# A change to a kernel

A Trainium2 kernel in Tile. Each change is traced through the code before it is run; then its result is given, and at the end why.

## The inputs

From the reference program:

~~~python
D_MODEL = 1024
BATCH = 1
SEQ = 2048
DEPTH = 1
CHUNK = 64
D_S5 = D_MODEL // 2
D_RWKV = D_MODEL - D_S5
S5_GROUP = 16
S5_GROUPS = D_S5 // S5_GROUP
S5_STATE = 64
RWKV_HEAD = 64
RWKV_HEADS = D_RWKV // RWKV_HEAD
W_RANK = 64
A_RANK = 64
G_RANK = 128
N_RW_COLS = 3 * D_RWKV + W_RANK + A_RANK + G_RANK
N_PROJ = D_S5 + N_RW_COLS
D_FF = 4 * D_MODEL
RMS_EPS = 1e-6
GN_EPS = 64e-5
DT_MIN = 1e-3
DT_MAX = 1e-1
kernel_name = "hymba_s5_rwkv7_sandwich_block"
_first_inputs = setup_inputs
_narrow_inputs = setup_inputs
~~~

The reference program's inputs, by name, type and shape:

~~~text
x: float32 [1, 2048, 1024]
g_pre_mix: float32 [1, 1024]
w_in: float32 [1, 1024, 2304]
s5_lam_re: float32 [1, 32, 64]
s5_lam_im: float32 [1, 32, 64]
s5_log_dt: float32 [1, 32]
s5_b_re: float32 [1, 32, 64, 16]
s5_b_im: float32 [1, 32, 64, 16]
s5_c_re: float32 [1, 32, 16, 64]
s5_c_im: float32 [1, 32, 16, 64]
s5_d: float32 [1, 512]
s5_w_glu: float32 [1, 512, 512]
s5_b_glu: float32 [1, 512]
rw_mu: float32 [1, 1792]
rw_w0: float32 [1, 512]
rw_w_up: float32 [1, 64, 512]
rw_a0: float32 [1, 512]
rw_a_up: float32 [1, 64, 512]
rw_g_up: float32 [1, 128, 512]
rw_k_k: float32 [1, 512]
rw_k_a: float32 [1, 512]
rw_r_k: float32 [1, 8, 64]
rw_gn_w: float32 [1, 512]
rw_gn_b: float32 [1, 512]
w_out: float32 [1, 1024, 1024]
g_post_mix: float32 [1, 1024]
g_pre_mlp: float32 [1, 1024]
w_ff_up: float32 [1, 1024, 4096]
w_ff_down: float32 [1, 4096, 1024]
g_post_mlp: float32 [1, 1024]
~~~

## The kernel

This version passes the check below. Parts that the changes do not touch are left out, as marked.

~~~python
import collections
import heapq
import math
from contextlib import ExitStack
import numpy as np
import concourse.bass as bass
import concourse.tile as tile
from concourse import mybir
F32 = mybir.dt.float32
F32R = mybir.dt.float32r
I32 = mybir.dt.int32
AF = mybir.ActivationFunctionType
ALU = mybir.AluOpType
AX = mybir.AxisListType
PSUM = bass.MemoryType.PSUM
DRAM = bass.MemoryType.DRAM
SEQ, DM, DFF = 2048, 1024, 4096
BLK = 512
# ... lines 19 to 30 left out
NPAR = _o
# ... lines 32 to 44 left out
def constants():
    c = np.zeros((128, NCON), np.float32)
    p = np.arange(128)
    def put(n, v):
        o, w = CO[n]
        c[:, o:o + w] = v
# ... lines 51 to 65 left out
    put("kc", kc)
# ... lines 67 to 71 left out
class Engine:
    def __init__(self, chip, name, eng):
        self.chip, self.name, self.eng = chip, name, eng
    def __getattr__(self, op):
        def f(*args, **kw):
            outs, ins = [], []
            for i, v in enumerate(args):
                if isinstance(v, bass.AP):
                    (ins if i else outs).append(v)
            for k, v in kw.items():
                if isinstance(v, bass.AP):
                    (outs if k in ("out", "accum_out") else ins).append(v)
            if self.chip.peek is not None:
                self.chip.peek.append((self.name, outs, ins))
                return
            getattr(self.eng, op)(*args, **kw)
            self.chip.count(self.name, op, outs, ins, kw)
        return f
class Chip:
    def __init__(self, nc):
        self.nc, self.peek = nc, None
        self.free, self.ready, self.used = collections.defaultdict(float), {}, {}
        for n in ("tensor", "vector", "scalar", "gpsimd", "sync"):
# ... lines 95 to 101 stand in the diff
        if e == "tensor":
# ... lines 103 to 109 stand in the diff
            two = psum or op not in ("tensor_scalar", "tensor_copy", "memset")
            return 66 + (1.04 if two else 0.53) * n
        if e == "scalar":
            return (50 if psum else 93) + 0.835 * n + 90 * isinstance(kw.get("bias", kw.get("scale")), bass.AP)
        if e == "gpsimd":
            return 150.0 * n if kw.get("op") == ALU.pow else 70 + 2.26 * n
        return 470
# ... lines 117 to 119 left out
    def needy(self, margin):
        t = self.free["tensor"]
        k = int(t / self.TICK)
        need = (self.WARM - self.cols[k]) * (0.42 if self.cols[k - 1] >= self.WARM else 0.84)
        left = (k + 1) * self.TICK - t
        return 0 < need and left - margin < need <= left
    def pe(self, t, d, op, outs, ins, kw):
        x = ins[0] if op == "transpose" else kw["rhs"]
        n = x.shape[0] / 128 * (x.free_size() if x.dtype == F32R else (2 if op == "transpose" else 4) * outs[0].free_size())
# ... lines 129 to 143 left out
    def count(self, e, op, outs, ins, kw):
        t = self.free[e]
        for x in ins + outs:
            if x.name in self.ready:
                r, w = self.ready[x.name]
                if e != "sync" or w != "sync" or x in ins:
                    r += self.delay(e, w)
                    t = max(t, r)
        for x in outs:
            old = self.old.pop(x.name, None)
            for r, w in (self.used.get(x.name, (0, e)), self.used.get(old, (0, e)), self.ready.get(old, (0, e))):
# ... lines 155 to 160 stand in the diff
            n = outs[0].nbytes
            self.dma = max(self.dma, t + 1150) + (n() if callable(n) else n) / 357
            end = self.dma + 780
        for x in ins:
            if x.name not in self.used or self.used[x.name][0] < end:
                self.used[x.name] = (end, e)
        for x in outs:
            self.ready[x.name] = (max(end, self.ready.get(x.name, (0,))[0]), e)
        if e != "sync":
            self.last = max(self.last, end)
D, NL, SR, TR, GR = 4, 2, 6, 14, 3
B1, B2 = 388.68856151740107, 3001.992325578925
ORDER, ORDER0 = 'ugkrv', 'krugv'
# ... lines 174 to 183 stand in the diff
        kw = {} if space is None else {"space": space}
        return (ctx or self.ctx).enter_context(self.tc.tile_pool(name=name, bufs=bufs, **kw))
    def tt(self, *shape, ring="t", spare=0):
        pool, bufs, width, live = self.rings[ring]
        while True:
            busy = set()
            for e in self.eq:
# ... lines 191 to 194 left out
            if len(live) < bufs - spare:
                break
# ... lines 197 to 207 left out
    def take(self, *shape):
# ... lines 209 to 212 left out
        raise RuntimeError("no room")
    def close(self, *xs):
        for x in xs:
            self.closed.add(x.name)
    def t(self, pool, shape, tag, dt=F32, bufs=None):
        kw = {} if bufs is None else {"bufs": bufs}
        x = pool.tile(list(shape), dt, tag=tag, name=tag, **kw)
        self.reuse(x, pool, tag, bufs or pool.bufs)
        return x
    def reuse(self, x, pool, tag, n):
# ... lines 223 to 225 left out
        q.append(x.name)
    def setup(self):
        nc, a = self.nc, self.a
        self.cp = self.pool("const")
        self.wp = self.pool("w", 3)
        self.ap = self.pool("act", 8)
        self.dr = self.pool("dram", space=DRAM)
# ... lines 233 to 237 left out
        par = self.t(self.cp, [128, NPAR], "par")
        self.par = lambda n, j=0: par[:, PCOL[n] + j:PCOL[n] + j + 1]
        self.parw = lambda n, w: par[:, PCOL[n]:PCOL[n] + w]
        self.loads = [(con, a["con"]), (par, a["par"])]
        self.rstd2 = self.t(self.cp, [128, 16], "rstd2")
        self.hT = self.t(self.dr, [DM, SEQ], "hT")
        self.yT = self.t(self.dr, [512, SEQ], "yT")
        self.uT = self.t(self.dr, [512, 8, SEQ // 8], "uT")
# ... lines 246 to 252 stand in the diff
        self.s5c = self.t(self.dr, [16, 128, 2, 256], "s5c")
        self.s5k = self.t(self.cp, [128, 7, 32], "s5k")
        self.s5d = self.t(self.cp, [16, 32], "s5d")
    def derived(self):
# ... lines 257 to 260 left out
        for n, src, w, m, b in (("omu", "mu", 14, -1.0, 1.0), ("w0h", "w0", 4, 0.5, 0.0), ("a0h", "a0", 4, 0.5, 0.0),
                                ("kah", "ka", 4, 0.5, 0.0), ("ka1", "ka", 4, -0.5, 1.0), ("bgh", "bglu", 4, 0.5, 0.0)):
            self.der[n] = d[:, o:o + w]
            steps.append((self.der[n], self.parw(src, w), m, b))
            o += w
        raws = []
        for n in ("wa_up", "g_up"):
            raw = self.t(self.ep, [128, BLK], "xc_", bufs=2).rearrange("p (a b) -> p a b", b=128)
            nc.sync.dma_start(out=raw, in_=a[n].rearrange("p (a b) -> p a b", b=128))
            raws.append(raw)
# ... lines 271 to 274 left out
        yield self.par("mu")
# ... lines 276 to 278 left out
        yield raws[0]
        for x, o in ((wh, 0), (ah, 64)):
            y, lo = raws[0][o:o + 64], wal[o:o + 64]
            nc.scalar.copy(x[0:64], y)
            nc.scalar.copy(x[64:128], y)
            nc.vector.tensor_tensor(out=lo, in0=y, in1=x[o:o + 64].bitcast(F32), op=ALU.subtract)
            yield
        yield raws[1]
# ... lines 287 to 293 stand in the diff
        ops, nc.peek = nc.peek, None
# ... lines 295 to 301 stand in the diff
                yield flag
    def fire(self, *flags):
        for flag in flags:
            self.done[flag] = self.nc.last
    def bank(self, tag, shape=(128, BLK), flag=None):
        ring, pool, n = self.banks[tag]
        while len(ring) == n and not self.done.get(ring[0], 1e12) <= self.now:
# ... lines 309 to 311 left out
        ring.append(flag)
        return self.t(pool, shape, tag)
    def elem(self):
# ... lines 315 to 321 stand in the diff
                t = nc.free[e]
                for x in own:
                    if x in nc.ready:
# ... lines 325 to 330 stand in the diff
            pi |= ins
            po |= outs
        return best
    def merge(self, streams):
        nc = self.nc
        t0 = max(nc.free.values()) if self.kept else 0.0
        h = self.kept + [[g, t0, i, None] for i, g in enumerate(streams)]
        while any(x not in self.kept for x in h) or self.eq:
            r = [x for x in h if x[3] is None]
            b = BURST if nc.needy(MARGIN) else 0.0
            x = min(r, key=lambda x: (x[1] - (b if x[0].__name__ in DENSE else 0.0)
                                      + OFFSETS.get(x[0].__name__, 0.0), x[2])) if r else None
            e = self.elem()
# ... lines 344 to 349 stand in the diff
                    self.fire(flag)
            elif x is None:
                raise RuntimeError([(y[0].__name__, y[3]) for y in h])
            else:
                g = x[0]
                nc.last = self.now = x[1]
# ... lines 356 to 362 left out
                if v is None:
                    x[1] = nc.last + (0 if g.__name__ in ("preps", "toks", "gramss") else SLACK)
                elif isinstance(v, float):
                    x[1] = nc.last + v
                elif v == "poll":
                    x[1] += 50
                    if x[1] > max(nc.free.values()) + 1e5:
                        raise RuntimeError([(y[0].__name__, y[3]) for y in h])
                elif v == "vector":
                    x[1] = max(x[1], nc.free[v])
                elif isinstance(v, bass.AP):
                    x[1] = max(x[1], nc.ready[v.name][0])
                elif v in self.done:
                    x[1] = max(nc.last, self.done[v] + SLACK)
                else:
                    x[3] = v
                    x[1] = nc.last
# ... lines 380 to 383 left out
    def split(self, hi, lo, src, scale=None, eng=None):
        nc = self.nc
        if scale is None:
            nc.scalar.activation(out=hi, in_=src, func=AF.Copy)
            (eng or nc.vector).tensor_tensor(out=lo, in0=src, in1=hi.bitcast(F32), op=ALU.subtract)
        else:
            nc.scalar.activation(out=hi, in_=src, func=AF.Copy, scale=scale)
# ... lines 391 to 416 stand in the diff
        nc = self.nc
        for i in range(nw):
            yield from self.need(("ws", self.wi))
            whi, wlo = self.whl.pop(self.wi)
            for k in range(4):
                if first is not None:
                    yield from self.need(first + (4 * i + k,))
                x = act[4 * i + k]
                f, l = i == 0 and k == 0, i == nw - 1 and k == 3
                nc.tensor.matmul(ps, lhsT=whi[:, k], rhs=x[0], start=f, stop=False)
                yield
                nc.tensor.matmul(ps, lhsT=whi[:, k], rhs=x[1], start=False, stop=False)
                yield
                nc.tensor.matmul(ps, lhsT=wlo[:, k], rhs=x[0], start=False, stop=l)
                if flag:
                    self.fire(flag + (4 * i + k,))
                if k == 3:
                    self.fire(("wu", self.wi))
                    self.wi += 1
# ... lines 436 to 442 left out
    def bcast(self, r4, flag, o=None):
        nc = self.nc
        ps = yield from self.bank("gr", flag=flag)
        for tt in range(4):
            dg = self.t(self.sm, [128, 128], "diag", bufs=2 if self.dyn else 1)
# ... lines 448 to 456 left out
    def phase1(self, blocks=NB):
        nc, a = self.nc, self.a
        cx = ExitStack()
        with cx:
# ... lines 461 to 464 left out
            self.pmm = self.pool("pmm", 2, PSUM, cx)
            self.pgr = self.pool("pgr", GR, PSUM, cx)
            self.ppo = self.pool("ppo", 1, PSUM, cx)
            self.pcu = self.pool("pcu", 2, PSUM, cx)
# ... lines 469 to 471 left out
            self.look, self.dyn = 12, False
# ... lines 473 to 478 left out
            h = self.t(p1, [128, 768], "sub")
            self.g16 = h.rearrange("p (n t) -> p n t", t=48)
            self.sub = [h[0:64, 256 * i:256 * i + 256].rearrange("p (a b) -> p a b", b=16) for i in range(3)]
            self.yc = self.t(p1, [128, 16, 32], "yc")
            self.st = [self.t(p1, [128, 2, 64], f"st{j}") for j in range(2)]
            order = []
            for b in range(blocks):
                order += [16, 17]
                for j in range(4):
                    order += [{"k": 8, "r": 4, "u": 0, "v": 12}[o] + j for o in (ORDER if b or j else ORDER0) if o in "kruv"]
            self.rb = {}
            self.lanes = [(self.t(p1, [128, 4, 256], f"lm{i}"), self.t(p1, [128, 2, 256], f"lt{i}")) for i in range(NL)]
            self.xs = [self.take(128, BLK) for _ in range(8)]
            for k, x in enumerate(self.xs):
                nc.sync.dma_start(out=x, in_=a["xT"][k * 128:(k + 1) * 128, 0:BLK])
            for x, src in self.loads:
                nc.sync.dma_start(out=x, in_=src)
# ... lines 496 to 504 stand in the diff
                self.wl += (glu + out[0::2] if b + 1 < NB else out)
# ... lines 506 to 512 stand in the diff
                        self.s5_tables(), self.s5_lane(0), self.s5_lane(1), self.s5_lane(2), self.s5_lane(3), self.rwouts(), self.zfirst()])
    def chains(self):
        for u in self.units:
# ... lines 516 to 525 left out
    def inputs(self):
        yield from self.first()
# ... lines 528 to 531 left out
    def first(self):
# ... lines 533 to 556 left out
        act = self.nact = []
        for k in range(8):
            x = xs[k]
# ... lines 560 to 566 stand in the diff
            yield "vector"
    def toks(self):
        for u in self.units:
# ... lines 570 to 600 left out
    def act_split(self, b):
# ... lines 602 to 605 left out
        def load(k):
            xs[k] = self.t(self.ep, [128, BLK], "xc_", bufs=2)
            nc.sync.dma_start(out=xs[k], in_=a["xT"][k * 128:(k + 1) * 128, t0:t0 + BLK])
        load(0)
        load(1)
        for k in range(8):
            yield from self.need(("act", b - 1, k))
            xc = xs.pop(k)
            yield xc
            nc.vector.scalar_tensor_tensor(out=xc, in0=xc, scalar=self.par("gpm", k), in1=self.rb[b],
# ... lines 616 to 622 stand in the diff
            self.fire(("in", b, k))
            yield "vector"
    def proj(self, flag, last=None, first=None):
        ps = yield from self.bank("mm", flag=flag)
        yield from self.product(ps, self.act, 2, last, first)
        return ps
    def shifted(self, ps, m, flag=None):
# ... lines 630 to 632 left out
        t1 = yield from self.tt(128, BLK)
        mu = self.par("mu", i)
        def f1():
            nc.scalar.activation(out=t1, in_=ps, func=AF.Copy, scale=self.der["omu"][:, i:i + 1])
        def f2():
            nc.vector.scalar_tensor_tensor(out=o[:, 1:], in0=ps[:, :BLK - 1], scalar=mu, in1=t1[:, 1:],
                                           op0=ALU.mult, op1=ALU.add)
            nc.vector.scalar_tensor_tensor(out=o[:, 0:1], in0=self.carry[:, i:i + 1], scalar=mu, in1=t1[:, 0:1],
                                           op0=ALU.mult, op1=ALU.add)
            nc.vector.tensor_copy(self.carry[:, i:i + 1], ps[:, BLK - 1:BLK])
        self.later(f1)
        self.later(f2, flag)
        self.close(t1)
        return o
    def rank_up(self, n, x, j, ps):
        mm, (whi, wlo) = self.nc.tensor.matmul, self.lora[n]
        if n == "g":
            for i, (w, y) in enumerate(((whi, x[0]), (wlo, x[0]), (whi, x[1]))):
                mm(ps, lhsT=w[:, j], rhs=y, start=i == 0, stop=i == 2)
        else:
            mm(ps, lhsT=whi[:, j], rhs=x, start=True, stop=False)
            mm(ps, lhsT=wlo[:, j], rhs=x[0:64] if n == "w" else x[64:128], start=False, stop=True)
    def block(self):
        nc, L = self.nc, self.later
        yield from self.need(("in", self.ub, 0))
        self.act = self.nact
        ps = yield from self.proj(("xwa", self.ub), first=("in", self.ub))
        xwa = yield from self.shifted(ps, 16, ("xwa", self.ub))
        self.wa = (self.t(self.ep, [128, BLK], "wahi", F32R), self.t(self.ep, [128, BLK], "walo", F32R))
        L(lambda: nc.scalar.activation(out=xwa[0:64], in_=xwa[0:64], func=AF.Tanh))
        for x, y, h, l in zip(self.wa, (xwa[0:64], xwa[64:128]), (0, 64), (64, 0)):
            hi, lo = x[h:h + 64], x[l:l + 64]
            L(lambda y=y, hi=hi: nc.scalar.copy(hi, y))
            L(lambda y=y, hi=hi, lo=lo: nc.vector.tensor_tensor(out=lo, in0=y, in1=hi.bitcast(F32), op=ALU.subtract),
              ("wa", self.ub) if h else None)
        self.close(xwa)
        ps = yield from self.proj(("xg0", self.ub))
        xg = yield from self.shifted(ps, 17, ("xg0", self.ub))
        self.xg = (self.t(self.ep, [128, BLK], "ghi", F32R), self.t(self.ep, [128, BLK], "glo", F32R))
        L(lambda: nc.scalar.activation(out=xg, in_=xg, func=AF.Tanh, scale=0.5))
        L(lambda: nc.vector.tensor_scalar(out=xg, in0=xg, scalar1=0.5, scalar2=0.5, op0=ALU.mult, op1=ALU.add))
        L(lambda: self.split(*self.xg, xg), ("xg", self.ub))
        self.close(xg)
    def tok_be(self, u):
# ... lines 677 to 681 left out
        for q in range(2):
            bet.append(self.t(self.up, [128, 4, 128], "bet", bufs=D))
# ... lines 684 to 690 left out
    def prep(self, u):
        nc, L = self.nc, self.later
        ep, up = self.ep, self.up
        b, j, s = u["b"], u["j"], u["s"]
        self.ub = b
        ch = lambda x: x.rearrange("p (c t) -> p c t", c=8)
        fl = lambda x: x.rearrange("p c t -> p (c t)")
        gr = lambda flag: self.bank("gr", flag=(flag, s))
        if j == 0:
            yield from self.block()
        yield from self.need(("wa", b))
        th = yield from self.tt(128, BLK)
        w = yield from self.tt(128, BLK)
        ta = yield from self.tt(128, BLK)
        psw = yield from gr("th")
        self.rank_up("w", self.wa[0], j, psw)
# ... lines 707 to 711 left out
        self.rank_up("a", self.wa[1], j, psa)
# ... lines 713 to 823 left out
    def grams(self, u):
        nc, L, up = self.nc, self.later, self.up
# ... lines 826 to 833 left out
        wr, lb, at = u["wr"], u["lb"], u["at"] = [], [], []
# ... lines 835 to 913 left out
    def inverse(self, u):
        nc, ep, s = self.nc, self.ep, u["s"]
        yield from self.need(("yd", s))
        at, yd, yc, g16, half = u["at"], u["yd"], self.yc, self.g16, self.half[u["j"] % 2]
# ... lines 918 to 928 left out
        def transpose(n):
            xc = self.t(ep, [128, 16, 32], "xc")
# ... lines 931 to 935 left out
        xc = transpose(128)
# ... lines 937 to 958 left out
        xc = transpose(96)
# ... lines 960 to 1072 left out
    def s5_params(self):
# ... lines 1074 to 1079 left out
        R = [m.rearrange("p a b -> p (a b)")[:, 512 * i:512 * i + 512] for m, _ in self.lanes for i in range(2)]
# ... lines 1081 to 1090 left out
        def par(*gs):
            gs = list(gs)
            while gs:
                for g in list(gs):
                    try:
                        next(g)
                    except StopIteration:
                        gs.remove(g)
                yield
# ... lines 1100 to 1213 left out
        put = lambda e, t: nc.sync.dma_start(out=pd[:, e], in_=t)
# ... lines 1215 to 1224 left out
        def factors():
# ... lines 1226 to 1249 left out
            x1, x2, t1, t2 = R[4:8]
# ... lines 1251 to 1502 left out
    def rwouts(self):
        nc = self.nc
        yield from self.need(*(("act", self.blocks - 1, k) for k in range(8)))
        A = [(self.t(self.ap, [128, BLK], "ahi", F32R), self.t(self.ap, [128, BLK], "alo", F32R)) for _ in range(4)]
        L = self.later
        for b in range(NB - 1):
            yield from self.need(*(("yT", 4 * b + j) for j in range(4)))
            for k in range(4):
# ... lines 1511 to 1513 left out
                L(lambda y=y, hi=hi: nc.scalar.activation(out=hi, in_=y, func=AF.Copy))
                L(lambda y=y, hi=hi, lo=lo: nc.vector.tensor_tensor(out=lo, in0=y, in1=hi.bitcast(F32), op=ALU.subtract),
                  ("rwi", b, k))
                self.close(y)
            for m in range(8):
                ps = yield from self.bank("mm", flag=("rwo", b, m))
                yield from self.product(ps, A, 1, first=("rwi", b))
# ... lines 1521 to 1524 left out
    def phase2(self):
        nc = self.nc
        cx = ExitStack()
        with cx:
            self.sm = self.pool("small2", 2, ctx=cx)
            self.look, self.dyn = 40, True
            self.rings = {"t": (self.pool("tmp2", 73, ctx=cx), 73, 512, set())}
            pmm = self.pool("pmm2", 6, PSUM, cx)
            pgr = self.pool("pgr2", 2, PSUM, cx)
# ... lines 1534 to 1540 stand in the diff
            self.fraw, self.fop = {}, {}
            self.plan()
            self.merge([self.dense(), self.posts(), self.hns(), self.finals(), self.rwin(), self.s5in(),
                        self.f_loads(), self.f_combine(), self.x_loads(), self.x_splits()])
    def hl(self):
        x = yield from self.tt(128, BLK)
        y = yield from self.tt(128, BLK)
        return x, y
    def zfirst(self):
        self.zact, self.z2 = ([[] for _ in range(NB)] for _ in range(2))
# ... lines 1551 to 1555 left out
    def s5in(self):
        for b in range(1, NB):
            if b >= 2:
                yield from self.need(("go", b - 2))
            for k in range(4):
                hi, lo = yield from self.hl()
                yield from self.zin(b, k, hi.bitcast(F32R), lo.bitcast(F32R))
    def zin(self, b, k, hi, lo):
        nc, L = self.nc, self.later
# ... lines 1565 to 1583 left out
        nc, L = self.nc, self.later
# ... lines 1585 to 1603 left out
        for hf in range(2):
            for fg in range(16):
                yield from self.ffup(hf, fg)
        for hf in range(2):
# ... lines 1608 to 1612 left out
    def glu(self, b):
        nc, L = self.nc, self.later
# ... lines 1615 to 1646 left out
        nc, L = self.nc, self.later
# ... lines 1648 to 1684 left out
    def posts(self):
        nc, L = self.nc, self.later
        for b in range(NB):
# ... lines 1688 to 1690 left out
            for m in range(8):
                x = yield from self.tt(128, BLK)
                nc.sync.dma_start(out=x, in_=self.a["xT"][128 * m:128 * m + 128, cols])
                xs.append(x)
# ... lines 1695 to 1697 left out
            yield from self.tsum(ss, ("ms", b), r4)
            rb = yield from self.bcast(r4, ("mb", b))
            sq = yield from self.hl()
            for m in range(8):
                x, h, q = xs[m], self.mix[b][m], ss if m == 0 else sq[m % 2]
                L(lambda h=h, m=m, rb=rb: nc.vector.scalar_tensor_tensor(out=h, in0=h, scalar=self.par("gpost", m), in1=rb,
# ... lines 1704 to 1714 left out
            yield from self.tsum(ss, ("hs", b), self.rstd2[:, 4 * b:4 * b + 4])
            self.close(ss, *sq)
            self.fire(("h", b))
# ... lines 1718 to 1723 stand in the diff
        for hf in range(2):
            rb = []
            for tb in range(2):
# ... lines 1727 to 1729 left out
                rb.append((yield from self.bcast(self.rstd2[:, 4 * b:4 * b + 4], ("hb", b), o)))
            for k in range(4):
# ... lines 1732 to 1734 left out
                for kk in (k, 4 + k):
                    for tb in range(2):
                        b = 2 * hf + tb
                        yield from self.need(("hw", b, kk))
# ... lines 1739 to 1789 stand in the diff
        for i, (src, at, room, name, fixed) in enumerate(self.feed):
            yield from self.need(src)
            if room:
                yield from self.need(room)
            if i >= 6:
                yield from self.need(("xs", i - 6))
            if fixed:
# ... lines 1797 to 1819 stand in the diff
            if i:
                yield from self.need(("fc", i - 1))
            x = {}
            for n in ("A21", "A22", "A11", "A12"):
                if n in ("A21", "A11"):
                    if i == 0:
                        yield from self.need(("ws", len(self.wl) - 1))
                    x[n] = self.t(self.wp, [128, 4, 128], "raw")
                else:
                    x[n] = yield from self.tt(128, 4, 128)
                nc.sync.dma_start(out=x[n], in_=s[("A11", "A12", "A21", "A22").index(n)])
# ... lines 1831 to 1833 left out
    def f_combine(self):
        nc = self.nc
        yield from self.need(("wu", len(self.wl) - 1))
        n = 0
        for i in range(len(self.sets)):
            x = {}
            for b in ("A21", "A22", "A11", "A12"):
                yield from self.need(("fl", i, b))
                x[b] = self.fraw.pop(("w", i, b))
# ... lines 1843 to 1848 left out
                if b == "A11":
                    break
            for name, _, _ in self.SEQ:
# ... lines 1852 to 1858 stand in the diff
                if name == "S2":
                    x["S2"] = yield from self.tt(128, 4, 128)
                    nc.vector.tensor_tensor(out=x["S2"], in0=x["S1"], in1=x["A11"], op=ALU.subtract)
                    yield
                elif name == "S3":
                    x["S3"] = x["A21"]
                    nc.vector.tensor_tensor(out=x["S3"], in0=x["A11"], in1=x["A21"], op=ALU.subtract)
                    self.fire(("fc", i))
                    yield
                elif name == "A12":
                    yield from self.need(("fl", i, "A12"))
                    x["A12"] = self.fraw.pop(("w", i, "A12"))
                elif name == "S4":
                    x["S4"] = x["S2"]
                    nc.vector.tensor_tensor(out=x["S4"], in0=x["A12"], in1=x["S2"], op=ALU.subtract)
                    self.close(x["A12"])
                    yield
                src = x[name]
                yield src
                self.split(hi, lo, src, eng=self.either())
                if name in ("S1", "A22", "S4"):
                    self.close(src)
# ... lines 1881 to 1884 left out
    def mms(self, ps, w, x, first, last):
        nc = self.nc
        nc.tensor.matmul(ps, lhsT=w[0], rhs=x[0], start=first, stop=False, skip_group_check=True)
# ... lines 1888 to 1899 left out
    def ffup(self, hf, fg):
        nc, L = self.nc, self.later
# ... lines 1902 to 1904 left out
        for j, (_, _, bn) in enumerate(self.SEQ):
# ... lines 1906 to 1916 left out
            if fg == 15:
                for k in range(4):
                    x = self.fop.pop(("x", hf, j, k))
                    if 4 * j + k >= 8:
                        self.close(*x)
                self.fire(("xu", hf, j))
# ... lines 1923 to 1934 left out
            else:
# ... lines 1936 to 1939 left out
                else:
                    L(lambda r=r, m=m, p=ps: add(r, m, p), ("bk", s, bn))
                    L(lambda r=r: nc.scalar.activation(out=r, in_=r, func=AF.Relu))
# ... lines 1943 to 1950 stand in the diff
        acc = self.acc[hf]
        first, last = g == 0, g == 7
        into = {0: "16", 1: "16", 2: "75", 3: "75", 4: "11", 5: "74", 6: "53"}
        for e in range(2):
# ... lines 1955 to 1957 left out
            for j, (_, _, bn) in enumerate(self.SEQ):
                if j < 4:
                    bank[bn] = yield from self.bank("mm", flag=("bk", s, bn))
# ... lines 1961 to 1968 left out
                if mp == 3:
                    for i in range(2):
                        n = f0 + 2 * j + i
                        x = self.fop.pop(("f", n))
                        if n % self.NFEED >= 8:
# ... lines 1974 to 1977 left out
                flag = ("mid" if j in (0, 2, 3) else "bk", s, bn)
                if first and j not in (1, 3):
                    a = acc[mp, into[j]] = yield from self.tt(128, BLK)
                    L(lambda a=a, p=ps: nc.scalar.copy(a, p), flag)
# ... lines 1982 to 1993 left out
    def fsum(self, hf, m, tb, y, end):
        nc, L = self.nc, self.later
# ... lines 1996 to 2001 left out
        else:
            end = end and m == 7 - tb
# ... lines 2004 to 2006 left out
        nc, L = self.nc, self.later
        for hf in range(2):
# ... lines 2009 to 2044 left out
def host_inputs(I):
# ... lines 2046 to 2054 left out
    o["w_in"] = tiles(I["w_in"][0], 8)
    o["w_glu"] = tiles(I["s5_w_glu"][0], 4)
    o["w_out"] = tiles(I["w_out"][0], 8)
# ... lines 2058 to 2067 left out
    two = lambda x, y: np.concatenate([x, y], 0)
# ... lines 2069 to 2092 left out
~~~

## The check

Each version is built for the chip and then run in the instruction-level simulator with its race detector on. The run must end, and the outputs must be finite and agree with the reference within bounds. A version can fail by a data race, a semaphore race, a deadlock, NaN or inf, wrong values, a read of memory that it has not written, or a refusal by the build. The simulator fills memory that was never written with NaN and refuses most reads of bytes that still belong to an earlier tile. Tile gives a tile its slot at its first write; tiles of one tag take their slots in the order in which the code first writes them, while other ready work may be reordered; a deadlock over slots is found when the kernel is built. The race detector takes semaphore waits and drains, with what follows from them, as order. Queue order serves between TensorE's matmuls and transposes, except in the row-tile case below; on another engine it does not order a compute instruction's write after an earlier compute instruction's read, whatever the distance. It also counts as data races, when nothing orders them, two engines on one PSUM bank and 32-partition quadrant, reads included; two matmuls from different row tiles of one tiling mode into one bank and quadrant; and two Pool instructions in which different Q7 cores both read or both write the same 16 partitions, the cores being counted from each operand's start partition. A wait on an engine's compute instruction covers its earlier compute instructions. Most reads of SBUF or PSUM bytes last written under another tensor's name are refused, padding included.

## Change 1, to the kernel above

~~~diff
--- before.py
+++ after.py
@@ -95,7 +95,20 @@
             setattr(self, n, Engine(self, n, getattr(nc, n)))
         self.old, self.dma = {}, 0.0
         self.last, self.cols = 0.0, collections.defaultdict(float)
-        self.pass_ = 0.42
+        self.held = []
+    def claim(self, t, d, take=True):
+        self.held = [h for h in self.held if h[1] > self.last - 5000]
+        for a, b in self.held:
+            if t + d <= a:
+                break
+            t = max(t, b)
+        if take:
+            self.held.append((t, t + d))
+            self.held.sort()
+        return t
+    def shares(self, e, op, ins):
+        n = sum(x.space != PSUM and x.free_size() > 1 for x in ins)
+        return e == "gpsimd" and n > 0 or e == "vector" and (n > 1 or n == len(ins) == 1 and op in ("tensor_scalar", "tensor_copy"))
     def price(self, e, op, outs, ins, kw):
         n = max(x.free_size() for x in outs[:1] + ins)
         psum = any(x.space == PSUM for x in ins)
@@ -103,7 +116,7 @@
             if op == "transpose":
                 return 0.84 * outs[0].free_size()
             n = kw["rhs"].free_size()
-            return self.pass_ * n if kw["rhs"].dtype == F32R else 1.68 * max(n, kw["lhsT"].free_size())
+            return 0.455 * n if kw["rhs"].dtype == F32R else 1.68 * max(n, kw["lhsT"].free_size())
         if e == "vector":
             if op == "reciprocal":
                 return 70 + 6.25 * n
@@ -155,6 +168,8 @@
                 r = r if w == e else r + self.delay(e, w)
                 t = max(t, r)
         d = self.price(e, op, outs, ins, kw)
+        if self.shares(e, op, ins):
+            t = self.claim(t, d)
         end = self.pe(t, d, op, outs, ins, kw) if e == "tensor" else t + d
         self.free[e] = end
         if e == "sync":
@@ -174,10 +189,12 @@
 SLACK, BURST, MARGIN = 199, 3017.2141520289756, 218
 DENSE = ('preps', 'rwouts')
 OFFSETS = {'s5_tables': -42, 's5_params': -636, 'norms': 352, 'inputs': -39, 'finals': 189, 'rwouts': -897, 'substitutes': -68, 'dense': -786, 'posts': -468, 'hns': 688, 's5_lane': 899, 'chains': -22, 'zfirst': 166, 'inverses': 214, 's5_setup': 208, 'toks': 77, 'gramss': -173}
+KEPT = ("w_in", "heads")
 class K:
     def __init__(self, tc, a, out):
         self.tc, self.nc, self.a, self.out = tc, Chip(tc.nc), a, out
         self.ctx = ExitStack()
+        self.urgent = 0
         self.eq, self.done, self.closed, self.slots = [], {}, set(), {}
         self.kept = [[self.w_loads(), 0.0, 5.3, None], [self.w_splits(), 0.0, 5.6, None]]
     def pool(self, name, bufs=1, space=None, ctx=None):
@@ -246,7 +263,7 @@
         self.sT = self.t(self.dr, [512, 8, SEQ // 8], "sT")
         self.mixT = [self.t(self.dr, [DM, BLK], f"mixT{b}") for b in range(NB - 1)]
         self.xT = [self.t(self.dr, [7, 4, 128, BLK], f"xT{i}") for i in range(2)]
-        self.fT = [self.t(self.dr, [16, 7, 128, BLK], f"fT{i}") for i in range(2)]
+        self.fT = [self.t(self.dr, [16, 7, 2, 128, BLK], f"fT{i}") for i in range(2)]
         self.pd = self.t(self.dr, [128, 9, 512], "pd")
         self.tz = [self.t(self.dr, [2, 128, 128], f"tz{i}") for i in range(4)]
         self.s5m = self.t(self.dr, [16, 128, 4, 256], "s5m")
@@ -287,7 +304,7 @@
         self.split(gh, gl, raws[1])
         nc.scalar.copy(bd, self.con("bd"))
         self.fire("lora")
-    def later(self, f, flag=None, first=False):
+    def later(self, f, flag=None, first=False, urgent=False):
         nc = self.nc
         nc.peek = []
         f()
@@ -295,7 +312,14 @@
         ins, outs = ({x.name for o in ops for x in o[i]} for i in (2, 1))
         own = {x.name for x in ops[0][2]} | {x.name for x in ops[0][1]}
         soon = first or any(x.space == PSUM for x in ops[0][2])
-        self.eq.append((f, flag, ops[0][0], ins, outs, own, soon))
+        e, o, x = ops[0]
+        d = nc.price(e, "tensor_tensor", o, x, {}) if nc.shares(e, "tensor_tensor", x) else 0
+        step = (f, flag, e, ins, outs, own, soon or urgent, d)
+        if urgent:
+            self.eq.insert(self.urgent, step)
+            self.urgent += 1
+        else:
+            self.eq.append(step)
     def need(self, *flags):
         for flag in flags:
             if flag not in self.done or self.done[flag] > self.now:
@@ -315,7 +339,7 @@
         nc = self.nc
         best = None
         pi, po = set(), set()
-        for i, (f, flag, e, ins, outs, own, soon) in enumerate(self.eq):
+        for i, (f, flag, e, ins, outs, own, soon, d) in enumerate(self.eq):
             if i == self.look:
                 break
             if not (ins & po or outs & pi or outs & po):
@@ -325,6 +349,8 @@
                         t = max(t, nc.ready[x][0] + nc.delay(e, nc.ready[x][1]))
                     if x in outs and x in nc.used and nc.used[x][1] != e:
                         t = max(t, nc.used[x][0] + nc.delay(e, nc.used[x][1]))
+                if d:
+                    t = nc.claim(t, d, False)
                 p = t - soon * (B2 if self.dyn else B1)
                 if best is None or p < best[2]:
                     best = (t, i, p)
@@ -344,6 +370,7 @@
             if e and (x is None or e[0] <= x[1]):
                 f, flag = self.eq[e[1]][:2]
                 del self.eq[e[1]]
+                self.urgent -= e[1] < self.urgent
                 nc.last = e[0]
                 f()
                 if flag:
@@ -391,26 +418,46 @@
             nc.vector.scalar_tensor_tensor(out=lo, in0=src, scalar=scale, in1=hi.bitcast(F32),
                                            op0=ALU.mult, op1=ALU.subtract)
     def w_loads(self):
-        for i, src in enumerate(self.wl):
-            if i >= 3:
-                yield from self.need(("ws", i - 3))
-            raw = self.t(self.wp, [128, 4, 128], "raw")
-            self.nc.sync.dma_start(out=raw, in_=src)
-            self.wraw[i] = raw
+        raws = []
+        for i, (key, src) in enumerate(self.wl):
+            d = self.wkept.get(key)
+            if d:
+                yield from self.need(("wk", key))
+                if i >= 3:
+                    yield from self.need(("wu", i - 3))
+                yield from self.need(("wa", i - 1))
+                w = self.t(self.wp, [128, 2, 4, 128], "whl", F32R)
+                self.fire(("wa", i))
+                self.nc.sync.dma_start(out=w.bitcast(F32), in_=d)
+            else:
+                if len(raws) >= 3:
+                    yield from self.need(("ws", raws[-3]))
+                raws.append(i)
+                w = self.t(self.wp, [128, 4, 128], "raw")
+                self.nc.sync.dma_start(out=w, in_=src)
+            self.wraw[i] = w, d
             self.fire(("wd", i))
             yield
     def w_splits(self):
-        for i in range(len(self.wl)):
+        last = {key: i for i, (key, _) in enumerate(self.wl)}
+        for i, (key, _) in enumerate(self.wl):
             yield from self.need(("wd", i))
-            if i >= 3:
-                yield from self.need(("wu", i - 3))
-            raw = self.wraw.pop(i)
-            yield raw
-            hi = self.t(self.wp, [128, 4, 128], "whi", F32R)
-            lo = self.t(self.wp, [128, 4, 128], "wlo", F32R)
-            v, g = self.nc.free["vector"], self.nc.free["gpsimd"]
-            self.split(hi, lo, raw, eng=self.nc.vector if self.dyn and v < g + 300 else self.nc.gpsimd)
-            self.whl[i] = (hi, lo)
+            w, d = self.wraw.pop(i)
+            if not d:
+                if i >= 3:
+                    yield from self.need(("wu", i - 3))
+                raw = w
+                yield raw
+                w = self.t(self.wp, [128, 2, 4, 128], "whl", F32R)
+                self.fire(("wa", i))
+                self.split(w[:, 0], w[:, 1], raw, eng=self.either())
+                if i < last[key] and key[0] in KEPT:
+                    d = self.wkept[key] = self.t(self.dr, [128, 2, 4, 128], "%s%d_%d" % key)
+                    self.nc.sync.dma_start(out=d, in_=w.bitcast(F32))
+                    self.fire(("wk", key))
+            else:
+                yield w
+            self.whl[i] = w[:, 0], w[:, 1]
             self.fire(("ws", i))
             yield
     def product(self, ps, act, nw, flag=None, first=None):
@@ -496,9 +543,11 @@
             for x in self.half + [self.g16, self.yc] + self.st:
                 nc.gpsimd.memset(x, 0.0)
             two = lambda w, ms: [w[m][:, 4 * i:4 * i + 4] for m in ms for i in range(2)]
-            self.wl = two(a["w_in"], order)
-            glu = [a["w_glu"][m] for m in range(4)]
-            out = two(a["w_out"], range(8))
+            keyed = lambda n, ms: [((n, m, i), a[n][m][:, 4 * i:4 * i + 4]) for m in ms for i in range(2)]
+            self.wl = keyed("w_in", order)
+            glu = [(("w_glu", m, 0), a["w_glu"][m]) for m in range(4)]
+            out = keyed("w_out", range(8))
+            out[1::2] = [(("heads", m, 1), x) for m, (_, x) in enumerate(out[1::2])]
             self.wl += out[1::2] * (NB - 1)
             self.wl += glu
             for b in range(NB):
@@ -506,7 +555,7 @@
             up = [[w for m in (2 * fg, 2 * fg + 1) for w in two(a["w_up"], (m,))] for fg in range(16)]
             down = [[a["w_down"][g, q, i] for i in range(4)] for g in range(8) for q in range(2)]
             self.sets = up + up + down + down
-            self.wi, self.wraw, self.whl = 0, {}, {}
+            self.wi, self.wraw, self.whl, self.wkept = 0, {}, {}, {}
             self.units = [dict(b=b, j=j, s=4 * b + j) for b in range(blocks) for j in range(4)]
             self.blocks = blocks
             self.merge([self.derived(), self.chains(), self.norms(), self.inverses(), self.substitutes(), self.toks(), self.inputs(), self.gramss(), self.preps(), self.s5_params(), self.s5_setup(),
@@ -560,7 +609,7 @@
             nc.vector.scalar_tensor_tensor(out=x, in0=x, scalar=self.par("gpm", k), in1=self.rb[0], op0=ALU.mult, op1=ALU.mult)
             hi = self.t(self.ap, [128, BLK], "ahi", F32R)
             lo = self.t(self.ap, [128, BLK], "alo", F32R)
-            self.split(hi, lo, x, eng=nc.gpsimd if k % 2 else nc.vector)
+            self.split(hi, lo, x, eng=self.either())
             act.append((hi, lo))
             self.close(x)
             self.fire(("in", 0, k))
@@ -616,7 +665,7 @@
                                            op0=ALU.mult, op1=ALU.mult)
             hi = self.t(self.ap, [128, BLK], "ahi", F32R)
             lo = self.t(self.ap, [128, BLK], "alo", F32R)
-            self.split(hi, lo, xc, eng=nc.gpsimd if k % 2 else nc.vector)
+            self.split(hi, lo, xc, eng=self.either())
             act.append((hi, lo))
             if k < 6:
                 load(k + 2)
@@ -1534,7 +1583,6 @@
             self.banks = {"mm": (collections.deque(), pmm, 6), "gr": (collections.deque(), pgr, 2)}
             self.mhalf = self.t(self.sm, [128, 8], "mhalf", bufs=1)
             nc.vector.memset(self.mhalf, -0.5)
-            nc.pass_ = 0.455
             self.yact, self.mix, self.mixs = ([[] for _ in range(NB)] for _ in range(3))
             self.hs = [None] * NB
             self.acc, self.fs, self.ys = [{}, {}], {}, [{}, {}]
@@ -1718,6 +1766,7 @@
     SEQ = (("A11", "B11", "a"), ("S2", "T2", "b"), ("S3", "T3", "c"), ("S1", "T1", "d"),
            ("A12", "B21", "a"), ("A22", "T4", "c"), ("S4", "B22", "d"))
     NOPS, NFEED = 8, 21
+    EARLY = (0, 1, 2, 4, 6)
     def hns(self):
         nc, L = self.nc, self.later
         at = {b: i for i, (_, b, _) in enumerate(self.SEQ)}
@@ -1739,51 +1788,58 @@
                         y = yield from self.tt(128, BLK)
                         nc.sync.dma_start(out=y, in_=self.hT[128 * kk:128 * kk + 128, BLK * b:BLK * b + BLK])
                         L(lambda y=y, kk=kk, r=rb[tb]: nc.vector.scalar_tensor_tensor(
-                            out=y, in0=y, scalar=self.par("gpmlp", kk), in1=r, op0=ALU.mult, op1=ALU.mult))
+                            out=y, in0=y, scalar=self.par("gpmlp", kk), in1=r, op0=ALU.mult, op1=ALU.mult), urgent=not hf)
                         x.append(y)
-                yield from self.sums(x, lambda n: self.xT[hf][at[n], k], lambda n: ("xt", hf, at[n], k))
+                yield from self.sums(x, lambda n: [self.xT[hf][at[n], k]], lambda n: ("xt", hf, at[n], k), not hf)
                 yield
             self.close(*rb)
-    def sums(self, x, to, flag):
-        nc, L = self.nc, self.later
+    def sums(self, x, to, flag, urgent=False):
+        nc = self.nc
+        L = lambda *a: self.later(*a, urgent=urgent)
         b11, b12, b21, b22 = x
-        def put(n, y):
+        def put(n, y, end):
             d = to(n)
-            L(lambda: nc.sync.dma_start(out=d, in_=y), flag(n))
-        sub = lambda o, y, z: L(lambda: nc.vector.tensor_tensor(out=o, in0=y, in1=z, op=ALU.subtract))
-        put("B11", b11)
+            if len(d) == 1:
+                L(lambda: nc.sync.dma_start(out=d[0], in_=y), flag(n))
+            else:
+                hi, lo = yield from self.hl()
+                L(lambda: nc.scalar.activation(out=hi.bitcast(F32R), in_=y, func=AF.Copy))
+                L(lambda: nc.vector.tensor_tensor(out=lo.bitcast(F32R), in0=y, in1=hi, op=ALU.subtract))
+                L(lambda: nc.sync.dma_start(out=d[0], in_=hi))
+                L(lambda: nc.sync.dma_start(out=d[1], in_=lo), flag(n))
+                self.close(hi, lo)
+            if end:
+                self.close(y)
+        def sub(o, y, z):
+            L(lambda: nc.vector.tensor_tensor(out=o, in0=y, in1=z, op=ALU.subtract))
         t1 = yield from self.tt(128, BLK)
         sub(t1, b12, b11)
-        self.close(b11)
+        yield from put("B11", b11, True)
         t2 = yield from self.tt(128, BLK)
         sub(t2, b22, t1)
-        put("T2", t2)
         sub(b12, b22, b12)
-        put("T3", b12)
-        self.close(b12)
-        put("T1", t1)
-        self.close(t1)
-        put("B21", b21)
+        yield from put("T2", t2, False)
+        yield from put("T3", b12, True)
+        yield from put("T1", t1, True)
         t4 = yield from self.tt(128, BLK)
         sub(t4, b21, t2)
-        self.close(b21, t2)
-        put("T4", t4)
-        self.close(t4)
-        put("B22", b22)
-        self.close(b22)
+        self.close(t2)
+        yield from put("B21", b21, True)
+        yield from put("T4", t4, True)
+        yield from put("B22", b22, True)
     def plan(self):
         f = self.feed = []
         for hf in range(2):
             for j in range(7):
                 for k in range(4):
-                    f.append((("xt", hf, j, k), self.xT[hf][j, k], ("xu", 0, j) if hf else None, ("x", hf, j, k), 4 * j + k < 8))
+                    f.append((("xt", hf, j, k), [self.xT[hf][j, k]], ("xu", 0, j) if hf else None, ("x", hf, j, k), 4 * j + k < 8))
         n = 0
         for hf in range(2):
             for g in range(8):
                 for j in range(7):
                     for i in range(2):
                         room = ("fu", n - self.NFEED) if n >= self.NFEED else ("xu", 1, min(6, n // 3))
-                        f.append((("ft", hf, 2 * g + i, j), self.fT[hf][2 * g + i, j], room, ("f", n), n % self.NFEED < 8))
+                        f.append((("ft", hf, 2 * g + i, j), [self.fT[hf][2 * g + i, j, p] for p in range(1 + (j in self.EARLY))], room, ("f", n), n % self.NFEED < 8))
                         n += 1
     def x_loads(self):
         nc = self.nc
@@ -1797,23 +1853,27 @@
                 hi, lo = (self.t(self.ap, [128, BLK], n, F32R) for n in ("ahi", "alo"))
             else:
                 hi, lo = (y.bitcast(F32R) for y in (yield from self.hl()))
-            nc.sync.dma_start(out=lo.bitcast(F32), in_=at)
+            if len(at) == 2:
+                nc.sync.dma_start(out=hi.bitcast(F32), in_=at[0])
+            nc.sync.dma_start(out=lo.bitcast(F32), in_=at[-1])
             self.fraw[i] = (hi, lo)
             self.fire(("xl", i))
             yield
     def x_splits(self):
         nc = self.nc
-        for i, (_, _, _, name, _) in enumerate(self.feed):
+        for i, (_, at, _, name, _) in enumerate(self.feed):
             yield from self.need(("xl", i))
             hi, lo = self.fraw.pop(i)
-            yield lo
-            self.split(hi, lo, lo.bitcast(F32), eng=self.either())
+            if len(at) == 1:
+                yield lo
+                self.split(hi, lo, lo.bitcast(F32), eng=self.either())
             self.fop[name] = (hi, lo)
             self.fire(("xs", i), name)
             yield
     def either(self):
         nc = self.nc
-        return nc.vector if nc.free["vector"] < nc.free["gpsimd"] + 300 else nc.gpsimd
+        v, g = (nc.claim(max(nc.free[e], nc.last), d, False) + d for e, d in (("vector", 600), ("gpsimd", 1230)))
+        return nc.vector if v < g + 100 else nc.gpsimd
     def f_loads(self):
         nc = self.nc
         for i, s in enumerate(self.sets):
@@ -1852,7 +1912,8 @@
                 if n >= self.NOPS:
                     yield from self.need(("fwu", n - self.NOPS))
                 if n % self.NOPS < 3:
-                    hi, lo = (self.t(self.wp, [128, 4, 128], t, F32R) for t in ("whi", "wlo"))
+                    w = self.t(self.wp, [128, 2, 4, 128], "whl", F32R)
+                    hi, lo = w[:, 0], w[:, 1]
                 else:
                     hi = (yield from self.tt(128, 4, 128)).bitcast(F32R)
                     lo = (yield from self.tt(128, 4, 128)).bitcast(F32R)
@@ -1943,8 +2004,9 @@
                 L(lambda r=r: nc.scalar.activation(out=r, in_=r, func=AF.Square))
         self.close(m)
         self.fire(("up", hf, fg))
-        yield from self.sums((t[4], t[6], t[5], u), lambda n: self.fT[hf][fg, [y for _, y, _ in self.SEQ].index(n)],
-                             lambda n: ("ft", hf, fg, [y for _, y, _ in self.SEQ].index(n)))
+        at = {y: i for i, (_, y, _) in enumerate(self.SEQ)}
+        yield from self.sums((t[4], t[6], t[5], u), lambda n: [self.fT[hf][fg, at[n], i] for i in range(1 + (at[n] in self.EARLY))],
+                             lambda n: ("ft", hf, fg, at[n]))
     def ffdown(self, hf, g, q):
         nc, L = self.nc, self.later
         f0 = 14 * (8 * hf + g)
~~~

### Trace

1. The hunks, in order.
- `Chip.claim`, `shares`, `price`, `count`: cost model only; they change emission order.
- `KEPT`, `self.urgent`: new state.
- `fT`: DRAM shape gains a dimension of 2.
- `later`, `elem`, `merge`: urgent steps enter at the front of `self.eq`.
- `w_loads`, `w_splits`: tags `whi` and `wlo` merge into `whl`; split weights are stored in DRAM tiles and reloaded; new flags `("wa", i)` and `("wk", key)`.
- `phase1`: `self.wl` carries keys.
- `first`, `act_split`, `either`: engine choice.
- `hns`, `sums`, `plan`, `x_loads`, `x_splits`, `ffup`: plane lists, `EARLY`, reordered subtractions.
- `f_combine`: tag `whl`.

2. Space. `whl` is 2×4×128×4 = 4096 bytes per partition, times 3 slots, 12 KiB. `whi` and `wlo` took 2 KiB × 3 × 2, the same 12 KiB. PSUM is untouched.

3. The flag name `("wa", i)`. Is it already in use? `block` fires `("wa", self.ub)` after the last subtract into `walo`, and `prep` has `yield from self.need(("wa", b))`, with b = 0..3. `w_splits` now runs `self.fire(("wa", i))` for i = 0, 1, 2, 3 in the same `self.done` dictionary. The names collide.

4. Trip b = 0. `order` starts `[16, 17]`, so weights 0 and 1 feed `xwa` and weights 2 and 3 feed `xg0`. `block` runs `proj(("xwa", 0))` and `proj(("xg0", 0))`, and `product` needs `("ws", 0)` to `("ws", 3)`. Each `("ws", i)` fires after `("wa", i)` in `w_splits`. When `block` returns, `("wa", 0)` to `("wa", 3)` are therefore all in `self.done`, at times already passed. `need(("wa", b))` tests `flag not in self.done or self.done[flag] > self.now`, so it holds the stream only if the real writer has by then been emitted and has overwritten the entry.

5. What that wait protected. `wahi` and `walo` are written only through `L(...)`, that is, deferred in `self.eq`. The chain is f1, f2 (three vector ops), Tanh, a copy and a subtract into `wahi`, then a copy and a subtract into `walo`. `rank_up("w", self.wa[0], j, psw)` emits its matmuls directly, outside the queue. Tile tracks dependencies in emission order. A matmul emitted before the deferred writer therefore reads a tile that has had no write and so no slot yet.

6. Is the chain emitted before `rank_up` anyway? `merge` emits a queued step when `e[0] <= x[1]`. Between the queueing and `rank_up`, `preps` emits the `xg0` product: 2×4×3 = 24 matmuls at 0.455×512 = 233 ns, about 5.6 µs of model time.
The chain by `price`: f1 478, f2 about 730, Tanh 520, copy 520, subtract 600 gives about 2.85 µs for `wahi`. `walo` writes `ins`/`outs` that overlap `xwa` only as reads, so its copy and subtract add up to about 1.1 µs. The total is near 4 µs plus cross-engine delays, if ScalarE and VectorE are free.
They are not free. They are not free for the whole window: `w_splits` puts a ScalarE copy per weight there for b = 0, and `s5_params` and, from b = 1, `grams` and `toks` compete, the lanes later. Only f1 and f2 read PSUM and get the `soon` bonus. The margin is about 1.5 µs, taken four times, b = 0..3. A weight stall inside the product lengthens the window. `delay` and the body of `tt` are left out, so the window cannot be settled exactly. The printed lines show that nothing enforces the order any more.

7. The failure if the window is missed. For b = 0 the matmul names `wahi` or `walo` before any write. For b ≥ 1 the tile is new, and its bytes belong to the previous block's tile or to none. Either case is a read of unwritten or foreign bytes. It is not a race between the matmul and the deferred writer, since Tile makes the later write wait for the read that was emitted first.

8. The reverse collision. `w_loads` needs `("wa", i - 1)` only for kept weights. Block 0 holds (2 + 16)×2 = 36 weights, so reuse starts at i = 36 and that wait never names 0..3.

9. Kept or not, decided at load time. `d = self.wkept.get(key)` is read when `w_loads` reaches i. At most three raw loads run ahead of the splits, a kept load waits for `("wu", i - 3)`, and a key returns after at least 32 entries for `w_in` and 8 for `heads`. The store is thus already emitted, and `need(("wk", key))` follows it. `self.wraw[i] = w, d` hands the same decision to `w_splits`. `fire(("wa", i))` runs for every i on one path or the other, so `need(("wa", i - 1))` can be met. The DRAM tags `"%s%d_%d" % key` are unique per key.

10. Slots of `whl`. Both paths wait for `("wu", i - 3)`. A kept load waits for `("wa", i - 1)`, and between that fire and the split there is no yield, so first writes follow i. A split after a kept load waits for `("wd", i)`, which follows load i − 1. The store reads `w.bitcast(F32)` after `split` has written both halves. `heads` keys: `out[1::2] * 3` stores on the first pass, and later uses, including `out` for the last block, reload the same data. `("w_out", m, 0)` and `w_glu` are not in `KEPT` and stay on the raw path.

11. Urgent steps. `hns` for hf = 0 inserts at `self.urgent`, in order among themselves, and `merge` decrements when an index below it leaves. They may pass earlier non-urgent steps. Their operands are fresh `tt` tiles and `rb[tb]`. The writer of `rb` is in `bcast`, whose deciding lines are left out; if it is queued without `urgent`, a reader could pass it. This stays open and adds risk of the same kind as step 7.

12. `sums` values. `sub(t1, b12, b11)` precedes `sub(b12, b22, b12)`, and the queue's `outs & pi` test holds the overwrite back. T3 is stored after it. `t2` is closed after `sub(t4, b21, t2)` is queued. In `put`, hi goes to plane 0 and lo = y − hi to plane 1. `ffup` writes `1 + (at[n] in EARLY)` planes and `plan` reads `1 + (j in EARLY)`: j = 0 uses two, j = 3 uses plane 0 only, loaded into `lo` by `at[-1]` and split. No unwritten plane is read, and the flag fires after the second store.

13. Operand legality. The new DMAs move F32 views on both sides, so none casts on the sync queue, which the Trainium skill, DMA: Bandwidth & Descriptors, reserves for GpSimd. `either()` feeds `split` SBUF operands only.

14. Weighing. The weight cache and the plane lists close on their own lines. The flag collision removes the one wait between the deferred writers of `wahi`/`walo` and the direct matmuls of `rank_up`. It depends on the modelled schedule, with a thin margin on busy engines and four trials. The forecast is a read of unwritten or foreign tile bytes in `rank_up`; a pass follows if the chain is emitted in time for every block.

Verdict before the run: it reads memory that it has not written, or goes out of bounds (chance of passing: 45 in 100).

### Result

The version read memory that it had not written, or went out of bounds.

~~~text
RuntimeError: Attempt to read data for sbuf tensor wahi_3035 (id: 444) accessed memory that's potentially conflicting with
  - wahi_433 (line 236, 
~~~

## Trying a fix

Steps 3 to 7 found this fault. The refused tensor `wahi_3035` is the tile that `block` makes and `rank_up` reads; the bytes still belong to the earlier `wahi_433`. The message is cut after "line 236,". The repair must give the flag of `w_loads` and `w_splits` a name of its own.

~~~diff
--- before.py
+++ after.py
@@ -426,7 +426,7 @@
                 if i >= 3:
                     yield from self.need(("wu", i - 3))
-                yield from self.need(("wa", i - 1))
+                yield from self.need(("wslot", i - 1))
                 w = self.t(self.wp, [128, 2, 4, 128], "whl", F32R)
-                self.fire(("wa", i))
+                self.fire(("wslot", i))
                 self.nc.sync.dma_start(out=w.bitcast(F32), in_=d)
             else:
@@ -450,5 +450,5 @@
                 yield raw
                 w = self.t(self.wp, [128, 2, 4, 128], "whl", F32R)
-                self.fire(("wa", i))
+                self.fire(("wslot", i))
                 self.split(w[:, 0], w[:, 1], raw, eng=self.either())
                 if i < last[key] and key[0] in KEPT:
~~~

With `wslot` used only by the weight streams, `("wa", b)` is fired only by the deferred subtract into `walo`, so `rank_up` cannot be emitted before it. The wait before a kept load keeps its meaning. The space does not change. The restored wait shifts the emission order. The open point of step 11, urgent steps passing a queued writer of `rb`, may show as a second fault that the first one hid. Chance of passing: 80 in 100.

The patched version passed the check.

The run confirms that the separate name restores the wait; the patched version was not run on a chip. The patch cures the fault and gives up no part of the change: kept loads, urgent steps and planes stay. The two hunks were run together, so neither is proven alone. The pass settles nothing about step 11 beyond this check. The key `("wa", b)` still covers `wahi` only through the order in which `elem` emits steps; no other printed flag needs mending.

## Why change 1 failed

The deciding rule comes from the code: flags are keys of one dictionary, `self.done`, and `need` lets a stream through once its key is present with a past time, whichever stream fired it.

In the kernel before change 1 only the `walo` subtract fired this key. The `wahi` steps stand earlier in `self.eq` and are ready no later, so `elem` emitted them first.

A chip would be harmed too (not run): Tile follows emission order, so the matmul would multiply stale bytes.

The trace in hindsight. Steps 3 to 5 decided it, by the right cause.

Step 6 is false in "f1 478": `scale` is an AP, so `price` adds 90, giving 50 + 0.835×512 + 90 = 568. The `wahi` chain is then about 2.94 µs, not "2.85". Its "near 4 µs" for the whole chain is false too: with both engines free, ScalarE copies into `walo` while VectorE subtracts into `wahi`, so only the last subtract of about 600 ns is added, and the printed prices give about 3.5 µs before delays.

Step 6 left the window open on the left-out `delay` and `tt`. The result settles that it was missed, in a block after the first, since an earlier `wahi` tile is named.

Step 11 rested on left-out `bcast` lines. The patched version keeps the urgent steps unchanged, so that doubt did not fail the simulator check.

To carry over. When a change adds a flag to a kernel's own trace-time scheduler, compare its name and index range with every existing `fire` and `need` key. A collision can silently void a wait, here the one between a deferred writer and a directly emitted reader.
